# A change to a kernel

A Trainium2 kernel in raw Bass. Each change is traced through the code before it is run; then its result is given, and at the end why.

## The inputs

From the reference program:

~~~python
D_MODEL = 1024
BATCH = 1
SEQ = 256
DEPTH = 2
CHUNK = 64
POOL_WIDTH = D_MODEL // 4
POOL_WINDOWS = (2, 4, 8, 16)
POOL_GROUPS = len(POOL_WINDOWS)
POOL_GROUP_DIM = POOL_WIDTH // POOL_GROUPS
CONV_WIDTH = D_MODEL // 4
CONV_KERNEL = 31
ATTN_HEADS = 8
HEAD_DIM = 64
ATTN_WIDTH = ATTN_HEADS * HEAD_DIM
N_BRANCH = 3
Q_BLOCK = 128
D_FF = 2816
N_EXPERTS = 8
TOP_K = 2
D_FF_EXPERT = 3584
EPS = 1e-6
N_DENSE = (DEPTH + 1) // 2
N_MOE = DEPTH // 2
OFF_POOL = 0
OFF_CONV = OFF_POOL + POOL_WIDTH
OFF_Q = OFF_CONV + 2 * CONV_WIDTH
OFF_K = OFF_Q + ATTN_WIDTH
OFF_V = OFF_K + ATTN_WIDTH
OFF_F = OFF_V + ATTN_WIDTH
OFF_G = OFF_F + ATTN_HEADS
IN_COLS = OFF_G + N_BRANCH * D_MODEL
kernel_name = "hybrid_pool_conv_fox_moe_trunk"
_drawn_inputs = setup_inputs
def setup_inputs(seed: int = 0) -> dict:
    key = jax.random.key(seed)
    ks = jax.random.split(key, 32)
    L, D = DEPTH, D_MODEL
    nrm = lambda k, shape, fan_in: jax.random.normal(k, shape, jnp.float32) * (fan_in ** -0.5)
    gain = lambda k, shape: 1.0 + 0.05 * jax.random.normal(k, shape, jnp.float32)
    small = lambda k, shape: 0.02 * jax.random.normal(k, shape, jnp.float32)
    return {
        "x": jax.random.normal(ks[0], (BATCH, SEQ, D), jnp.float32),
        "g_mix": gain(ks[1], (L, D)),
        "w_in": nrm(ks[2], (L, D, IN_COLS), D),
        "b_gate": small(ks[3], (L, N_BRANCH * D)),
        "b_forget": jax.random.uniform(ks[4], (L, ATTN_HEADS), jnp.float32, 1.0, 6.0),
        "pool_w": nrm(ks[5], (L, POOL_GROUPS, POOL_GROUP_DIM, POOL_GROUP_DIM), POOL_GROUP_DIM),
        "pool_scale": gain(ks[6], (L, POOL_WIDTH)),
        "conv_w": nrm(ks[7], (L, CONV_KERNEL, CONV_WIDTH), CONV_KERNEL),
        "conv_b": small(ks[8], (L, CONV_WIDTH)),
        "conv_ln_g": gain(ks[9], (L, CONV_WIDTH)),
        "conv_ln_b": small(ks[10], (L, CONV_WIDTH)),
        "q_norm_g": gain(ks[11], (L, HEAD_DIM)),
        "k_norm_g": gain(ks[12], (L, HEAD_DIM)),
        "w_br_pool": nrm(ks[13], (L, POOL_WIDTH, D), POOL_WIDTH),
        "w_br_conv": nrm(ks[14], (L, CONV_WIDTH, D), CONV_WIDTH),
        "w_br_attn": nrm(ks[15], (L, ATTN_WIDTH, D), ATTN_WIDTH),
        "w_out": nrm(ks[16], (L, D, D), D),
        "g_ffn": gain(ks[17], (L, D)),
        "ffn_w1": nrm(ks[18], (N_DENSE, D, D_FF), D),
        "ffn_w3": nrm(ks[19], (N_DENSE, D, D_FF), D),
        "ffn_w2": nrm(ks[20], (N_DENSE, D_FF, D), D_FF),
        "router_w": nrm(ks[21], (N_MOE, D, N_EXPERTS), D),
        "exp_w1": nrm(ks[22], (N_MOE, N_EXPERTS, D, D_FF_EXPERT), D),
        "exp_w3": nrm(ks[23], (N_MOE, N_EXPERTS, D, D_FF_EXPERT), D),
        "exp_w2": nrm(ks[24], (N_MOE, N_EXPERTS, D_FF_EXPERT, D), D_FF_EXPERT),
    }
def setup_inputs(seed=0):
    import zlib
    import numpy as np
    out = dict(_drawn_inputs(seed))
    spreads = {}
    factors = {'b_gate': 2.678, 'conv_ln_b': 2.748, 'k_norm_g': 3.007}
    for name, (base, spread) in spreads.items():
        noise = np.random.default_rng([zlib.crc32(name.encode()), seed]).standard_normal(out[name].shape)
        drawn = base * np.exp(spread * noise) if base else spread * noise
        out[name] = __import__('jax').numpy.asarray(drawn.astype(out[name].dtype))
    for name, factor in factors.items():
        out[name] = (out[name] * factor).astype(out[name].dtype)
    return out
~~~

## The kernel

This version passes the check below. Parts that the changes do not touch are left out, as marked.

~~~python
from contextlib import ExitStack
import numpy as np
import concourse.bass as bass
from concourse import mybir
F32 = mybir.dt.float32
F32R = mybir.dt.float32r
I32 = mybir.dt.int32
U32 = mybir.dt.uint32
ALU = mybir.AluOpType
ACT = mybir.ActivationFunctionType
AX_X = mybir.AxisListType.X
P = 128
D = 1024
KC = D // P
S = 256
TT = S // P
DEPTH = 2
HEADS = 8
HD = 64
# ... lines 20 to 33 left out
C_IDENT, C_HALVES, C_UPTO, C_ONES, C_AFTER, C_BEFORE, C_MASK, C_IOTA, C_POOL = range(9)
# ... lines 35 to 65 left out
    columns = [OFF_CONV, OFF_CONV + 256, OFF_Q, OFF_Q + 256, OFF_K, OFF_K + 256, OFF_V, OFF_V + 256, OFF_POOL]
# ... lines 67 to 73 left out
def trunk(nc, xt, consts, params, w_in, w_br_pool, w_br_conv, w_br_attn, w_out,
          ffn_w1, ffn_w3, ffn_w2, exp_w1, exp_w3, exp_w2, out):
    with ExitStack() as ctx:
# ... lines 77 to 80 left out
        bank = [ctx.enter_context(nc.psum_tensor(f"bank{i}", [P, 512], F32)) for i in range(8)]
# ... lines 82 to 92 left out
        rt = sb("rt", [P, 512])
        rinv = sb("rinv", [P, 512])
        ones = sb("ones", [P, P])
        warm = sb("warm", [P, 1])
        f8 = rinv[0:8, S:2 * S]
        with ExitStack() as mix:
            def mb(name, shape, dt=F32):
                return mix.enter_context(nc.sbuf_tensor(name, shape, dt))
            fg = mb("fg", [P, 6, TT * HEADS])
            negmax = mb("negmax", [P, 2, 2])
            psum_ = mb("prob_sum", [P, 2, 2])
            pinv = mb("prob_inv", [P, 2, 2])
            half = mb("half_bias", [P, 24])
            yH = mb("y_high", [P, 8, S], F32R)
            yL = mb("y_low", [P, 8, S], F32R)
            gate = mb("gate", [P, 24, S])
            zp = mb("zp", [P, CONVC, PAD + S])
# ... lines 110 to 116 stand in the diff
        attn = rt[:, S:2 * S], rinv[:, S:2 * S]
        qk = hf
        qsq = gate[:, 20:24, :].rearrange("p a b -> p (a b)").rearrange("p (u n) -> p u n", u=2)
        pt_ = gate[:, 18:20, :]
        pooled = gate[:, 16:18, :]
        zero = sb("zero", [P, 512], F32R)
        sl = sb("sl", [P, 512])
        gu = sb("gu", [P, 512])
        sb("fill_g", [P, 16])
        gH = sb("g_high", [P, 512], F32R)
        gL = sb("g_low", [P, 512], F32R)
        htH = sb("ht_high", [P, TT, D], F32R)
        htL = sb("ht_low", [P, TT, D], F32R)
        sb("fill_hg", [P, 16])
        hgH = sb("hg_high", [P, KC, P], F32R)
        hgL = sb("hg_low", [P, KC, P], F32R)
        geH = sb("ge_high", [P, 512], F32R)
        geL = sb("ge_low", [P, 512], F32R)
        xacc = sb("xacc", [P, TT, D])
        ysb = sb("ysb", [P, D])
        permG = sb("perm_gated", [P, TT, P])
        permT = sb("perm_t", [P, S])
        perm = sb("perm", [P, TT, P], F32R)
        lg = sb("lg", [P, TT, 8])
        top = sb("top", [P, TT, 8])
        topi = sb("topi", [P, TT, 8], U32)
        topf = sb("topf", [P, TT, 8])
        wt = sb("wt", [P, 4, TT])
        pick = sb("pick", [P, 2, TT, 8])
        tmp8 = sb("tmp8", [P, TT, 8])
        cnt = sb("cnt", [P, 6, 8])
        over = sb("over", [P, EXTRA_JOBS, 8])
        jobs = sb("jobs", [P, 3, TT, 12])
        jobf = sb("jobf", [P, 16])
# ... lines 151 to 157 stand in the diff
            dve_step act_step wf_high wf_low zeros par_in tables ones_set f_raw f_copied d_y
            d_silu d_mult d_high d_low d_res
            r_logits r_lg r_exp r_pick r_rank fill fill_act
            m_zero m_silu m_mult m_t m_high m_low m_yout m_gather m_gout m_perm m_permt m_ptout
            m_comb m_add jobs_ready stored""".split()
        s = {n: sem(n) for n in names}
        x_in = [sem(f"x_in{m}") for m in range(4)]
        raw_in = [sem(f"raw_in{i}") for i in range(RAW)]
        def C(i, n=1):
            return cst[:, i:i + n, :].rearrange("p a b -> p (a b)")
        def A(l, i, n=1):
            return par[:, l, i:i + n]
        ident = C(C_IDENT)
        def fold(ap, k):
            return ap.rearrange("p (k n) -> p k n", k=k)
        def num(c, r):
            return c if isinstance(r, int) and r == 0 else r * RAW + c
        def unit_ready(eng, l, u):
            if UNIT_LAST[u]:
                eng.wait_ge(s["used"], BASE[l] + UNIT_PIECE[u] + 1)
            else:
                eng.wait_ge(s["unit_part"], PARTS * l + UNIT_LAST[:u + 1].count(False))
        def x_ready(eng, nn, m):
# ... lines 181 to 184 left out
            else:
                eng.wait_ge(s["unit_used_dve"], len(DVE_UNITS) * (nn // 2) + DVE_UNITS.index(33 + m) + 1)
# ... lines 187 to 190 left out
        def split_high(act, c, r=0):
# ... lines 192 to 194 left out
            nc.scalar.activation(wh[c % SPLIT][:], raw[c % RAW][:], ACT.Copy).then_inc(s["high_done"], 1)
        def split_low(dve, c, r=0):
            dve.wait_ge(s["high_done"], num(c + 1, r))
            nc.vector.tensor_tensor(wl[c % SPLIT][:], raw[c % RAW][:], wh[c % SPLIT][:].bitcast(F32),
                                    ALU.subtract).then_inc(s["split_done"], 1)
# ... lines 200 to 202 left out
        def products(pe, dst, terms, start=True, stop=True):
            for i, (lh, ll, rh, rl) in enumerate(terms):
# ... lines 205 to 210 left out
        def _(sp):
# ... lines 212 to 217 left out
            for l in range(DEPTH):
                for n, (src, k) in enumerate(pieces_of_mixer(l, w_in, w_br_pool, w_br_conv, w_br_attn, w_out)):
# ... lines 220 to 222 left out
                if l == 0:
                    load_piece(sp, DENSE0, 0, d1[:, :, 0:S], KC)
                    load_piece(sp, DENSE0 + 1, 0, d3[:, :, 0:S], KC)
                    with sp.Fori(0, (DENSE_BLOCKS - 1) // 2) as i:
                        for u in range(2):
                            c = DENSE0 + 2 + 3 * u
                            at = bass.ds(i * (2 * S) + (u + 1) * S, S)
                            load_piece(sp, c, i, d1[:, :, at], KC)
                            load_piece(sp, c + 1, i, d3[:, :, at], KC)
# ... lines 232 to 244 left out
                        load_piece(sp, c + u, r, e2[one, bass.ds(b + u, 1)].rearrange("e b p k n -> (e b p) k n"), 2)
                up(MOE0, j * EXP_BLOCKS, bass.ds(0, 512))
                with sp.Fori(0, EXP_BLOCKS - 1) as i:
                    r = j * EXP_BLOCKS + i
                    up(MOE0 + 4, r, bass.ds(i * 512 + 512, 512))
                    down(MOE0 + 8, r, i * 2)
                down(MOE0 + JOB_PIECES - 2, j * EXP_BLOCKS, 2 * (EXP_BLOCKS - 1))
            job(0, 0)
            sp.wait_ge(s["jobs_ready"], 1)
            njobs = sp.value_load(jobi[0:1, 12:13], min_val=EXPERTS, max_val=EXPERTS + EXTRA_JOBS)
            with sp.Fori(1, njobs) as j:
                job(j, sp.value_load(jobi[0:1, bass.ds(j, 1)], min_val=0, max_val=EXPERTS - 1))
            for q in range(4):
                sp.wait_ge(s["m_add"], njobs * 4 + (q + 1))
                t, c = q // 2, 512 * (q % 2)
                sp.dma_start(out[0, t * P:t * P + P, c:c + 512], xacc[:, t, c:c + 512]).then_inc(s["stored"], 16)
            sp.wait_ge(s["stored"], 64)
# ... lines 262 to 275 stand in the diff
                if m == 0:
                    nc.scalar.activation(warm[:], warm[:], ACT.Sqrt)
                x_ready(act, nn, m)
                nc.scalar.activation(hf[:, 2 * m:2 * m + 2, :], xT[:, 2 * m:2 * m + 2, :],
                                     ACT.Square).then_inc(s["squares"], 1)
            def norm(nn, ahead=()):
                act.wait_ge(s["norm_stats"], nn + 1)
                nc.scalar.activation(rt[:, 0:S], bank[3][:, 0:S], ACT.Sqrt, bias=A(0, A_EPS),
                                     scale=1.0 / D).then_inc(s["norm_root"], 1)
                for c in ahead[:1]:
                    split_high(act, c)
                for g in range(4):
                    act.wait_ge(s["norm_h"], 8 * nn + 2 * g + 2)
                    nc.scalar.activation(hH[:, 2 * g:2 * g + 2, :], hf[:, 2 * g:2 * g + 2, :],
                                         ACT.Copy).then_inc(s["h_high_done"], 1)
                for c in ahead[1:]:
                    split_high(act, c)
            def mixer(l):
# ... lines 294 to 298 left out
                act.wait_ge(s["f_soft"], 2 * l + 1)
                nc.scalar.activation(fg[:, 2, :], fg[:, 1, :], ACT.Exp, scale=-1.0).then_inc(s["act_step"], 1)
                act.wait_ge(s["act_step"], 2 * l + 1)
                nc.scalar.activation(fg[:, 3, :], fg[:, 2, :], ACT.Ln, bias=C(C_ONES)[:, 0:1]).then_inc(s["act_step"], 1)
                def gate_out(u):
# ... lines 304 to 307 left out
                                                   bias=half[:, g:g + 1], scale=0.5)
                    ins.then_inc(s["unit_used_act"], 1)
                def merged_high(m):
                    act.wait_ge(s["merged"], 4 * l + m + 1)
                    nc.scalar.activation(hH[:, 2 * m:2 * m + 2, :], hf[:, 2 * m:2 * m + 2, :], ACT.Copy,
                                         scale=0.5).then_inc(s["merged_high"], 1)
                for n in range(3, MIX_PIECES):
                    if 16 <= n <= 23:
                        h = n - 16
                        act.wait_ge(s["prob_t"], 8 * l + h + 1)
                        if h:
                            act.wait_ge(s["pv"], 8 * l + h)
                        nc.scalar.activation(probT[:], bank[6][:, 0:384], ACT.Copy).then_inc(s["prob_t_out"], 1)
                    if 14 <= n <= 21:
                        h = n - 14
                        act.wait_ge(s["max_done"], 2 * (8 * l + h) + 2)
                        for t, (a, z) in enumerate(((0, 128), (128, 384))):
# ... lines 325 to 330 stand in the diff
                    if n == 15:
                        act.wait_ge(s["y_full"], 2 * l + 1)
                        nc.scalar.activation(yH[:, 0:2, :], yf[:], ACT.Copy).then_inc(s["y_high_done"], 1)
                    if n >= 18 and n <= 24 and n % 2 == 0:
                        c = (n - 18) // 2
                        act.wait_ge(s["values_copied"], 4 * l + c + 1)
                        nc.scalar.activation(yH[:, 4 + c, :], attn[c % 2], ACT.Copy).then_inc(s["y_high_done"], 1)
                    if n == 20:
                        act.wait_ge(s["ln_zc"], 2 * l + 2)
                        nc.scalar.activation(cs[:], cv[:], ACT.Square).then_inc(s["ln_sq"], 1)
                    if n == 22:
                        act.wait_ge(s["ln_var"], l + 1)
                        nc.scalar.activation(rt[:, 0:S], bank[3][:, S:2 * S], ACT.Sqrt, bias=A(0, A_EPS),
                                             scale=1.0 / 256).then_inc(s["ln_root"], 1)
                    if n == 23:
                        act.wait_ge(s["ln_v"], 2 * l + 2)
                        nc.scalar.activation(cs[:], cv[:], ACT.Tanh, scale=0.5).then_inc(s["ln_th"], 1)
                    if n == 24:
                        act.wait_ge(s["y_full"], 2 * l + 2)
                        nc.scalar.activation(yH[:, 2:4, :], yf[:], ACT.Copy).then_inc(s["y_high_done"], 1)
# ... lines 351 to 356 left out
                        nc.scalar.activation(qsq[:, u % 2, :], bank[UNIT_BANK[u]][:], ACT.Square).then_inc(s["qk_sq"], 1)
                    split_high(act, b + n)
                    if n == 4:
                        unit_ready(act, l, 1)
                        nc.scalar.activation(cs[:].rearrange("p c t -> p (c t)"), bank[1][:], ACT.Tanh,
                                             scale=0.5).then_inc(s["unit_used_act"], 1)
                    if 6 <= n <= 9:
                        u = n - 4
                        act.wait_ge(s["qk_stats"], 4 * l + u - 1)
                        if u > P_Q:
                            act.wait_ge(s["unit_used_dve"], len(DVE_UNITS) * l + DVE_UNITS.index(u - 1) + 1)
                        q = u < P_K
                        nc.scalar.activation(rt[:], bank[6 + u % 2][:], ACT.Sqrt,
                                             bias=A(0, A_EPS64 if q else A_EPS),
                                             scale=1.0 if q else 1.0 / HD).then_inc(s["qk_root"], 1)
                    if 9 <= n <= 11:
                        u = n - 3
# ... lines 374 to 379 stand in the diff
                        c = (n - 17) // 2
                        act.wait_ge(s["pv"], 8 * l + 2 * c + 2)
                        if c >= 2:
                            act.wait_ge(s["y_low_done"], 6 * l + LOW_ORDER[4 + c - 2])
                        nc.scalar.activation(attn[c % 2], bank[7][:, 0:S], ACT.Copy).then_inc(s["values_copied"], 1)
                    if n == 26:
                        merged_high(0)
                        merged_high(1)
                squares(2 * l + 1, 0)
                squares(2 * l + 1, 1)
                if l == 0:
                    split_high(act, b + MIX_PIECES)
                squares(2 * l + 1, 2)
                if l == 0:
                    split_high(act, b + MIX_PIECES + 1)
                squares(2 * l + 1, 3)
            def dense():
                norm(1)
                def block_steps(par_, before):
# ... lines 399 to 401 left out
                    nc.scalar.activation(gH[:], gu[:], ACT.Copy).then_inc(s["d_high"], 1)
# ... lines 403 to 415 left out
            def experts():
# ... lines 417 to 419 left out
                for f in range(8):
                    act.wait_ge(s["fill"], f + 1)
                    dst = (htH if f < 4 else htL)[:, f % 4 // 2, 512 * (f % 2):512 * (f % 2) + 512]
                    nc.scalar.activation(dst, bank[f % 7][:], ACT.Copy).then_inc(s["fill_act"], 1)
                for f in range(8, 12):
                    act.wait_ge(s["fill"], f + 1)
                    dst = xacc[:, f % 4 // 2, 512 * (f % 2):512 * (f % 2) + 512]
                    nc.scalar.activation(dst, bank[f % 7][:], ACT.Copy).then_inc(s["fill_act"], 1)
# ... lines 428 to 430 left out
                def gather_out(g, count):
                    act.wait_ge(s["m_gather"], count + g + 1)
                    dst = (hgH if g < 2 else hgL)[:, 4 * (g % 2):4 * (g % 2) + 4, :]
                    nc.scalar.activation(dst, fold(bank[GATHER_BANKS[g]][:], 4), ACT.Copy).then_inc(s["m_gout"], 1)
                def y_out(j):
                    act.wait_ge(s["m_zero"], 1)
                    act.wait_ge(s["used"], j * JOB_PIECES + MOE0)
                    for h in range(2):
                        nc.scalar.activation(ysb[:, 512 * h:512 * h + 512], bank[2 + h][:], ACT.Copy).then_inc(s["m_yout"], 1)
                def t_high(count):
                    act.wait_ge(s["m_t"], count)
                    nc.scalar.activation(geH[:], bank[4][:], ACT.Copy).then_inc(s["m_high"], 1)
# ... lines 443 to 447 left out
                def job(j):
# ... lines 449 to 471 left out
                    nc.scalar.activation(permT[:], bank[1][:, 0:S], ACT.Copy).then_inc(s["m_ptout"], 1)
# ... lines 473 to 482 left out
            for l in range(DEPTH):
                nc.scalar.activation(half[:], A(l, A_BGATE, 24), ACT.Copy, scale=0.5).then_inc(s["wf_high"], 1)
                nc.scalar.activation(wfH[:], A(l, A_WF, SMALL), ACT.Copy).then_inc(s["wf_high"], 1)
# ... lines 486 to 488 left out
        def _(dve):
# ... lines 490 to 495 left out
            def norm(nn):
# ... lines 497 to 499 left out
                def low(g):
                    dve.wait_ge(s["h_high_done"], 4 * nn + g + 1)
                    nc.vector.tensor_tensor(hL[:, 2 * g:2 * g + 2, :], hf[:, 2 * g:2 * g + 2, :],
                                            hH[:, 2 * g:2 * g + 2, :].bitcast(F32),
                                            ALU.subtract).then_inc(s["h_low_done"], 1)
                for k in range(KC):
                    nc.vector.scalar_tensor_tensor(
                        out=hf[:, k, :], in0=xT[:, k, :], scalar=A(nn // 2, (A_GMIX, A_GFFN)[nn % 2] + k),
                        in1=rinv[:, 0:S], op0=ALU.mult, op1=ALU.mult).then_inc(s["norm_h"], 1)
# ... lines 509 to 511 left out
            def mixer(l):
# ... lines 513 to 524 left out
                dve.wait_ge(s["f_logits"], l + 1)
                step(nc.vector.tensor_tensor(
                    fg[:, 0, :].rearrange("p (t h) -> p t h", t=TT), bank[3][:, 256:272].rearrange("p (t h) -> p t h", t=TT),
                    A(l, A_BF, 8).unsqueeze(1).to_broadcast([P, TT, HEADS]), ALU.add))
                stepped()
                nc.vector.scalar_tensor_tensor(out=fg[:, 1, :], in0=fg[:, 0, :], scalar=-1.0, in1=fg[:, 0, :],
                                               op0=ALU.mult, op1=ALU.max).then_inc(s["f_soft"], 1)
                nc.vector.tensor_scalar(fg[:, 4, :], fg[:, 0, :], 0.0, None, ALU.min).then_inc(s["f_soft"], 1)
                taps = [(c, k) for k in range(TAPS) for c in range(CONVC)]
                tapped = [0]
                def run_taps(n):
                    for c, k in taps[tapped[0]:tapped[0] + n]:
                        tapped[0] += 1
                        w = A(l, A_CONVW + c * TAPS + k)
                        if k == 0:
                            step(nc.vector.tensor_scalar(cv[:, c, :], zp[:, c, 0:S], w, A(l, A_CONVB + c), ALU.mult, ALU.add))
                            continue
                        dve.wait_ge(s["dve_step"], steps[0] - (k < TAPS - 1))
                        ins = nc.vector.scalar_tensor_tensor(out=cv[:, c, :], in0=zp[:, c, k:k + S], scalar=w,
                                                             in1=cv[:, c, :], op0=ALU.mult, op1=ALU.add)
                        if k < TAPS - 1:
                            step(ins)
                        else:
                            ins.then_inc(s["ln_taps"], 1)
                def head_max(h):
                    dve.wait_ge(s["scores"], 8 * l + h + 1)
                    for t, (a, z) in enumerate(((0, 128), (128, 384))):
                        nc.vector.tensor_reduce(negmax[:, h % 2, t:t + 1], bank[4 + h % 2][:, a:z], AX_X, ALU.max,
                                                negate=True).then_inc(s["max_done"], 1)
                def head_norm(h):
# ... lines 555 to 557 left out
                    for t, (a, z) in enumerate(((0, 128), (128, 384))):
                        nc.vector.tensor_scalar(prob[:, h % 2, a:z], prob[:, h % 2, a:z], pinv[:, h % 2, t:t + 1],
                                                None, ALU.mult).then_inc(s["prob_done"], 1)
                def branch(u):
# ... lines 562 to 566 left out
                    ins = nc.vector.scalar_tensor_tensor(out=to, in0=g, scalar=1.0, in1=fold(bank[UNIT_BANK[u]][:], 2),
                                                         op0=ALU.add, op1=ALU.mult)
                    ins.then_inc(s["unit_used_dve"], 1)
                    if br:
                        dve.wait_ge(s["unit_used_dve"], len(DVE_UNITS) * l + DVE_UNITS.index(u) + 1)
                        ins = nc.vector.tensor_tensor(dst, dst, g, ALU.add)
# ... lines 573 to 576 left out
                def residual(u):
                    m = u - 33
                    unit_ready(dve, l, u)
                    nc.vector.tensor_tensor(xT[:, 2 * m:2 * m + 2, :], xT[:, 2 * m:2 * m + 2, :],
                                            fold(bank[UNIT_BANK[u]][:], 2), ALU.add).then_inc(s["unit_used_dve"], 1)
                def merged_low(m):
                    dve.wait_ge(s["merged_high"], 4 * l + m + 1)
                    nc.vector.scalar_tensor_tensor(
                        out=hL[:, 2 * m:2 * m + 2, :], in0=hf[:, 2 * m:2 * m + 2, :], scalar=0.5,
                        in1=hH[:, 2 * m:2 * m + 2, :].bitcast(F32), op0=ALU.mult,
                        op1=ALU.subtract).then_inc(s["merged_low"], 1)
                for n in range(3, MIX_PIECES):
# ... lines 589 to 592 left out
                    if n == 14:
                        dve.wait_ge(s["pool_lin"], l + 1)
                        for c in range(2):
                            ins = nc.vector.tensor_scalar(yf[:, c, :], bank[3][:, c * S:c * S + S], A(l, A_PSCALE + c),
                                                          None, ALU.mult)
                        ins.then_inc(s["y_full"], 1)
                    if n == 16:
                        dve.wait_ge(s["y_high_done"], 6 * l + 1)
                        nc.vector.tensor_tensor(yL[:, 0:2, :], yf[:], yH[:, 0:2, :].bitcast(F32),
                                                ALU.subtract).then_inc(s["y_low_done"], 1)
                    if n >= 19 and n <= 25 and n % 2 == 1:
                        c = (n - 19) // 2
                        dve.wait_ge(s["y_high_done"], 6 * l + HIGH_ORDER[4 + c])
                        nc.vector.tensor_tensor(yL[:, 4 + c, :], attn[c % 2], yH[:, 4 + c, :].bitcast(F32),
                                                ALU.subtract).then_inc(s["y_low_done"], 1)
                    if n == 19:
                        dve.wait_ge(s["ln_mean"], l + 1)
                        for c in range(CONVC):
                            nc.vector.scalar_tensor_tensor(out=cv[:, c, :], in0=bank[3][:, 0:S], scalar=-1.0 / 256,
                                                           in1=cv[:, c, :], op0=ALU.mult, op1=ALU.add).then_inc(s["ln_zc"], 1)
                    if n == 22:
# ... lines 614 to 616 left out
                        for c in range(CONVC):
                            step(nc.vector.scalar_tensor_tensor(out=cv[:, c, :], in0=cv[:, c, :], scalar=A(l, A_LNG + c),
                                                                in1=rinv[:, 0:S], op0=ALU.mult, op1=ALU.mult))
                        stepped()
                        for c in range(CONVC):
                            nc.vector.tensor_scalar(cv[:, c, :], cv[:, c, :], A(l, A_LNB + c), None,
                                                    ALU.add).then_inc(s["ln_v"], 1)
                    if n == 23:
                        dve.wait_ge(s["ln_th"], l + 1)
                        step(nc.vector.scalar_tensor_tensor(out=cs[:], in0=cs[:], scalar=1.0, in1=cv[:],
                                                            op0=ALU.add, op1=ALU.mult))
                        stepped()
                        nc.vector.tensor_scalar(yf[:], cs[:], 0.5, None, ALU.mult).then_inc(s["y_full"], 1)
                    if n == 24:
                        dve.wait_ge(s["y_high_done"], 6 * l + HIGH_ORDER[2])
                        nc.vector.tensor_tensor(yL[:, 2:4, :], yf[:], yH[:, 2:4, :].bitcast(F32),
                                                ALU.subtract).then_inc(s["y_low_done"], 1)
# ... lines 634 to 648 left out
                    split_low(dve, b + n)
                    if n == 4:
                        dve.wait_ge(s["unit_used_act"], len(ACT_UNITS) * l + 1)
                        step(nc.vector.tensor_scalar(cs[:], cs[:], 0.5, 0.5, ALU.mult, ALU.add))
                        stepped()
                        nc.vector.tensor_tensor(zp[:, :, PAD:], cs[:], fold(bank[0][:], 2),
                                                ALU.mult).then_inc(s["unit_used_dve"], 1)
                        dve.wait_ge(s["unit_used_dve"], len(DVE_UNITS) * l + 1)
                    if 6 <= n <= 9:
                        u = n - 4
                        dve.wait_ge(s["qk_root"], 4 * l + u - 1)
                        step(nc.vector.reciprocal(rinv[:], rt[:]))
                        stepped()
                        nc.vector.scalar_tensor_tensor(
                            out=qk[:, 2 * (u - 2):2 * (u - 2) + 2, :], in0=fold(bank[UNIT_BANK[u]][:], 2),
                            scalar=A(l, A_QG if u < P_K else A_KG), in1=fold(rinv[:], 2),
# ... lines 665 to 672 stand in the diff
                    run_taps(TAPS_AT.get(n, 0))
                residual(33)
                residual(34)
                if l == 0:
                    split_low(dve, b + MIX_PIECES)
                residual(35)
                if l == 0:
                    split_low(dve, b + MIX_PIECES + 1)
                residual(36)
                dve.wait_ge(s["unit_used_dve"], len(DVE_UNITS) * (l + 1))
            def dense():
                norm(1)
                nc.vector.memset(zero[:].bitcast(F32), 0.0).then_inc(s["zeros"], 1)
                def block_steps(par_, before):
                    dve.wait_ge(s["d_silu"], before + 1)
                    nc.vector.tensor_tensor(gu[:], sl[:], bank[2 + par_][:], ALU.mult).then_inc(s["d_mult"], 1)
                    dve.wait_ge(s["d_high"], before + 1)
                    nc.vector.tensor_tensor(gL[:], gu[:], gH[:].bitcast(F32), ALU.subtract).then_inc(s["d_low"], 1)
# ... lines 691 to 701 left out
                for m in range(4):
# ... lines 703 to 706 left out
                    nc.vector.tensor_tensor(xT[:, 2 * m:2 * m + 2, :], xT[:, 2 * m:2 * m + 2, :], fold(bank[4 + m][:], 2),
                                            ALU.add).then_inc(s["d_res"], 1)
                dve.wait_ge(s["d_res"], 4)
            def route():
                iota8 = C(C_IOTA)[:, 0:8]
# ... lines 712 to 717 left out
                step(nc.vector.tensor_copy(lg[:], bank[7][:, 0:16].rearrange("p (t e) -> p t e", t=TT)))
                stepped()
                for t in range(TT):
                    step(nc.vector.max(top[:, t, :], lg[:, t, :]))
                stepped()
                for t in range(TT):
                    step(nc.vector.max_index(topi[:, t, :], top[:, t, :], lg[:, t, :]))
                nc.vector.tensor_tensor(wt[:, 0, :], top[:, :, 1], top[:, :, 0], ALU.subtract).then_inc(s["r_lg"], 1)
# ... lines 726 to 728 left out
                for t in range(TT):
# ... lines 730 to 733 left out
                nc.vector.tensor_tensor(sel, pick[:, 0], pick[:, 1], ALU.add).then_inc(s["r_pick"], 1)
                split_low(dve, MOE0 + 1)
                dve.wait_ge(s["r_rank"], 1)
                nc.vector.tensor_copy(jobs[:, 1, :, 0:8], bank[7][:, 32:48].rearrange("p (t e) -> p t e", t=TT)).then_inc(s["tables"], 1)
# ... lines 738 to 740 left out
            def job_table():
                iota8 = C(C_IOTA)[:, 0:8]
                dve.wait_ge(s["r_exp"], 1)
                step(nc.vector.tensor_scalar(wt[:, 2, :], wt[:, 1, :], 1.0, None, ALU.add))
# ... lines 745 to 747 left out
                step(nc.vector.tensor_tensor(wt[:, 2, :], wt[:, 1, :], wt[:, 3, :], ALU.mult))
                stepped()
                for t in range(TT):
                    step(nc.vector.tensor_scalar(tmp8[:, t, :], pick[:, 1, t, :], wt[:, 2, t:t + 1], None, ALU.mult))
                stepped()
                for t in range(TT):
                    step(nc.vector.scalar_tensor_tensor(out=jobs[:, 2, t, 0:8], in0=pick[:, 0, t, :], scalar=wt[:, 3, t:t + 1],
                                                        in1=tmp8[:, t, :], op0=ALU.mult, op1=ALU.add))
                stepped()
                step(nc.vector.tensor_scalar(cnt[:, 1, :], cnt[:, 0, :], P + 0.5, None, ALU.is_gt))
                step(nc.vector.tensor_scalar(cnt[:, 4, :], iota8, -1.0, 16.0, ALU.mult, ALU.add))
                stepped()
                step(nc.vector.tensor_tensor(cnt[:, 2, :], cnt[:, 1, :], cnt[:, 4, :], ALU.mult))
                stepped()
                step(nc.vector.max(cnt[:, 3, :], cnt[:, 2, :]))
                step(nc.vector.tensor_reduce(cnt[:, 5, 0:1], cnt[:, 1, :], AX_X, ALU.add))
                stepped()
                for k in range(EXTRA_JOBS):
                    step(nc.vector.scalar_tensor_tensor(out=over[:, k, :], in0=cnt[:, 2, :], scalar=cnt[:, 3, k:k + 1],
                                                        in1=cnt[:, 1, :], op0=ALU.is_equal, op1=ALU.mult))
                stepped()
                for k in range(EXTRA_JOBS):
                    for q in range(3):
                        step(nc.vector.tensor_tensor(tmp8[:], jobs[:, q, :, 0:8],
                                                     over[:, k, :].unsqueeze(1).to_broadcast([P, TT, 8]), ALU.mult))
                        stepped()
                        step(nc.vector.tensor_reduce(jobs[:, q, :, 8 + k:9 + k], tmp8[:], AX_X, ALU.add))
                        stepped()
                step(nc.vector.tensor_scalar(jobs[:, 1, :, 8:8 + EXTRA_JOBS], jobs[:, 1, :, 8:8 + EXTRA_JOBS], -float(P), None, ALU.add))
                step(nc.vector.tensor_copy(jobf[:, 0:8], iota8))
                step(nc.vector.tensor_scalar(jobf[:, 8:8 + EXTRA_JOBS], cnt[:, 3, 0:EXTRA_JOBS], -1.0, 16.0, ALU.mult, ALU.add))
                step(nc.vector.tensor_scalar(jobf[:, 12:13], cnt[:, 5, 0:1], float(EXPERTS), None, ALU.add))
# ... lines 780 to 783 left out
            def make_perm(q, dst, j):
                for t in range(TT):
                    nc.vector.tensor_scalar(dst[:, t, :], C(C_IOTA), jobs[:, 1, t, bass.ds(j, 1)], jobs[:, q, t, bass.ds(j, 1)],
                                            ALU.is_equal, ALU.mult).then_inc(s["m_perm"], 1)
            def add_rows(count):
                for q, b in enumerate((4, 7, 5, 6)):
                    dve.wait_ge(s["m_comb"], count + q + 1)
                    dst = xacc[:, q // 2, 512 * (q % 2):512 * (q % 2) + 512]
                    nc.vector.tensor_tensor(dst, dst, bank[b][:], ALU.add).then_inc(s["m_add"], 1)
            def experts():
# ... lines 794 to 801 left out
                def mult(count, up_done):
                    dve.wait_ge(s["used"], up_done)
                    dve.wait_ge(s["m_silu"], count)
                    nc.vector.tensor_tensor(gu[:], sl[:], bank[1][:], ALU.mult).then_inc(s["m_mult"], 1)
                def t_low(count):
                    dve.wait_ge(s["m_high"], count)
                    nc.vector.tensor_tensor(geL[:], bank[4][:], geH[:].bitcast(F32), ALU.subtract).then_inc(s["m_low"], 1)
                def job(j):
# ... lines 810 to 812 left out
                    mult(r0 + 1, j * JOB_PIECES + (MOE0 + 4))
# ... lines 814 to 818 left out
                    with dve.Fori(0, EXP_BLOCKS - 1) as i:
# ... lines 820 to 825 left out
                        mult(r + 2, r * RAW + (MOE0 + 8))
# ... lines 827 to 840 left out
            for l in range(DEPTH):
                dve.wait_ge(s["wf_high"], 2 * l + 2)
                nc.vector.tensor_tensor(wfL[:], A(l, A_WF, SMALL), wfH[:].bitcast(F32), ALU.subtract).then_inc(s["wf_low"], 1)
# ... lines 844 to 846 left out
        def _(pe):
# ... lines 848 to 853 left out
            def small_h(dst, at, nn):
                terms = []
                for k in range(KC):
                    if k % 2 == 0:
                        pe.wait_ge(s["h_low_done"], 4 * nn + k // 2 + 1)
                    terms = [(wfH[:, at + 8 * k:at + 8 * k + P], wfL[:, at + 8 * k:at + 8 * k + P], hH[:, k, :], hL[:, k, :])]
                    ins = products(pe, dst, terms, start=k == 0, stop=k == KC - 1)
                ins.then_inc(s["f_raw"], 1)
            def small_turn(b, at, count, name):
                pe.wait_ge(s["f_copied"], count)
                for t in range(TT):
                    ins = pe.transpose(bank[b][:, at + 8 * t:at + 8 * t + 8], f8[:, t * P:t * P + P], C(C_IDENT)[0:8, 0:8])
                ins.then_inc(s[name], 1)
            def bank_free(l, u):
                v = UNIT_BEFORE[u]
                if v is not None:
                    who, name = (ACT_UNITS, "unit_used_act") if v in ACT_UNITS else (DVE_UNITS, "unit_used_dve")
                    pe.wait_ge(s[name], len(who) * l + who.index(v) + 1)
            def channel_unit(l, u, H, L, act_h, act_l, columns, between=None, before=None):
# ... lines 873 to 884 left out
                ins.then_inc(s["used" if UNIT_LAST[u] else "unit_part"], 1)
            def mixer(l):
# ... lines 887 to 889 left out
                def q_k_stats(u):
# ... lines 891 to 893 left out
                    pe.matmul(bank[6 + u % 2][:], C(C_HALVES), qsq[:, u % 2, :], start=True, stop=True).then_inc(s["qk_stats"], 1)
                def pool_means():
                    pe.wait_ge(s["unit_used_act"], len(ACT_UNITS) * l + 4)
                    pe.wait_ge(s["f_soft"], 2 * l + 2)
                    for c in range(2):
                        for g in range(2):
                            w = C_POOL + 3 * (2 * c + g)
                            lo = 128 * c + 64 * g
                            pe.matmul(bank[3][64 * g:64 * g + 64, c * S:c * S + S], pt_[:, 0, lo:lo + 64], C(w, 2),
                                      start=True, stop=False)
                            ins = pe.matmul(bank[3][64 * g:64 * g + 64, c * S + P:c * S + S], pt_[:, 1, lo:lo + 64], C(w + 2),
                                            start=False, stop=True)
                    ins.then_inc(s["pooled_ready"], 1)
                def pool_map():
                    pe.wait_ge(s["pool_in_ready"], l + 1)
                    for c in range(2):
                        ins = pe.matmul(bank[3][:, c * S:c * S + S], A(l, A_POOLW + P * c, P), pooled[:, c, :], start=True, stop=True)
                    ins.then_inc(s["pool_lin"], 1)
                def ln_sum(src, at, name):
# ... lines 913 to 932 stand in the diff
                        pe.wait_ge(s["prob_t_out"], 8 * l + h)
                    for t in range(3):
                        ins = pe.transpose(bank[6][:, t * P:t * P + P], prob[:, h % 2, t * P:t * P + P], ident)
                    ins.then_inc(s["prob_t"], 1)
                def head_values(h):
                    pe.wait_ge(s["prob_t_out"], 8 * l + h + 1)
                    if h >= 2 and h % 2 == 0:
                        pe.wait_ge(s["values_copied"], 4 * l + h // 2)
                    rows = slice(64 * (h % 2), 64 * (h % 2) + 64)
                    v = slice(HD * h, HD * h + HD)
                    pe.matmul(bank[7][rows, 0:S], vt[:, 0, v], probT[:, 0:S], start=True, stop=False)
                    pe.matmul(bank[7][rows, P:S], vt[:, 1, v], probT[:, S:S + P], start=False,
                              stop=True).then_inc(s["pv"], 1)
                for n in range(P_BRPOOL):
                    H, L = take_piece(pe, b + n)
                    if n in (P_V, P_V + 1, P_POOL):
                        bank_free(l, n)
                        for t in range(TT):
                            if t and n == P_V:
                                q_k_stats(n - 1)
                            ins = products(pe, bank[UNIT_BANK[n]][:, t * 256:t * 256 + 256], [
                                (hH[:, k, t * P:t * P + P], hL[:, k, t * P:t * P + P], H[:, k, :], L[:, k, :])
                                for k in range(KC)])
                        ins.then_inc(s["used"], 1)
                    else:
                        channel_unit(l, n, H, L, hH, hL, 0, (lambda: q_k_stats(n - 1)) if 3 <= n <= 5 else None)
                    if n == 0:
# ... lines 960 to 965 stand in the diff
                        pool_map()
                    if n == 15:
                        pe.wait_ge(s["y_full"], 2 * l + 1)
                        pe.wait_ge(s["ln_taps"], 2 * l + 2)
                        ln_sum(cv, 0, "ln_mean")
                    if n == 18:
                        pe.wait_ge(s["ln_sq"], l + 1)
                        ln_sum(cs, S, "ln_var")
                    if 10 <= n <= 17:
                        head_scores(n - 10)
                    if 12 <= n <= 19:
                        head_turn(n - 12)
                    if 13 <= n <= 20:
                        head_values(n - 13)
                u = 21
                for n in range(P_BRPOOL, P_OUT):
# ... lines 982 to 1036 left out
            def experts():
                small_h(bank[7][:, S:2 * S], 64, 3)
                for f in range(12):
# ... lines 1040 to 1045 left out
                    for k in range(4):
                        a = src[:, 4 * half_ + k, t * P:t * P + P]
                        ins = pe.transpose(bank[f % 7][:, k * P:k * P + P], a if f >= 8 else a.bitcast(F32), ident)
                    ins.then_inc(s["fill"], 1)
                pe.wait_ge(s["r_pick"], 1)
                sel = [jobs[:, 0, t, 0:8] for t in range(TT)]
                pe.matmul(bank[7][:, 32:40], C(C_BEFORE), sel[0], start=True, stop=True)
                pe.matmul(bank[7][:, 40:48], C(C_ONES), sel[0], start=True, stop=False)
                pe.matmul(bank[7][:, 40:48], C(C_BEFORE), sel[1], start=False, stop=True)
                pe.matmul(bank[7][:, 64:72], C(C_ONES), sel[0], start=True, stop=False)
                pe.matmul(bank[7][:, 64:72], C(C_ONES), sel[1], start=False, stop=True).then_inc(s["r_rank"], 1)
                def gather(g):
                    src = htH if g < 2 else htL
                    for k in range(4):
                        ch = 4 * (g % 2) + k
                        for t in range(TT):
                            ins = pe.matmul(bank[GATHER_BANKS[g]][:, k * P:k * P + P], src[:, t, ch * P:ch * P + P],
                                            perm[:, t, :], start=t == 0, stop=t == TT - 1)
# ... lines 1064 to 1071 left out
                def turn(count):
                    pe.wait_ge(s["m_mult"], count)
                    for k in range(4):
                        ins = pe.transpose(bank[4][:, k * P:k * P + P], gu[:, k * P:k * P + P], ident)
# ... lines 1076 to 1086 left out
                def combine(count):
                    for q, b in enumerate((4, 7, 5, 6)):
# ... lines 1089 to 1100 left out
                def job(j):
# ... lines 1102 to 1124 left out
                    for t in range(TT):
                        ins = pe.transpose(bank[1][:, t * P:t * P + P], permG[:, t, :], ident)
# ... lines 1127 to 1143 left out
    row, col = np.arange(P)[:, None], np.arange(P)[None, :]
# ... lines 1145 to 1155 left out
def layer_params(i, l):
    out = np.zeros((P, N_PARAM), np.float32)
    def put(at, a):
        out[:, at:at + a.shape[1]] = a
# ... lines 1160 to 1170 left out
    put(A_BF, np.broadcast_to(np.asarray(i["b_forget"][l])[None, :], (P, HEADS)))
    out[:, A_EPS] = EPS
    out[:, A_EPS64] = EPS * HD
    for g in range(4):
        lo, at = HD * (g % 2), A_POOLW + P * (g // 2) + HD * (g % 2)
        out[lo:lo + HD, at:at + HD] = i["pool_w"][l][g]
    put(A_WF, np.asarray(i["w_in"][l])[:, OFF_F:OFF_G].reshape(KC, P, HEADS).transpose(1, 0, 2).reshape(P, -1))
# ... lines 1178 to 1197 left out
~~~

## The check

Each version is built for the chip and then run in the instruction-level simulator with its race detector on. The run must end, and the outputs must be finite and agree with the reference within bounds. A version can fail by a data race, a semaphore race, a deadlock, NaN or inf, wrong values, a read of memory that it has not written, or a refusal by the build. The simulator fills memory that was never written with NaN and refuses most reads of bytes that still belong to an earlier tile.

## Change 1, to the kernel above

~~~diff
--- before.py
+++ after.py
@@ -110,7 +110,11 @@
             cv = mb("cv", [P, CONVC, S])
             cs = mb("cs", [P, CONVC, S])
             vt = mb("vt", [P, TT, 512])
-            decay = mb("decay", [P, 2, 3, P])
+            crow = mb("bias_rows", [64, 3 * P], F32R)
+            maskr = mb("mask_r", [P, P], F32R)
+            identr = mb("ident_r", [P, P], F32R)
+            nlf = mb("neg_log_forget", [P, TT, 64])
+            sel8 = mb("head_rows", [64, 8], F32R)
             prob = mb("prob", [P, 2, 384])
             probT = mb("probT", [P, 384])
         yf = cs
@@ -151,7 +155,7 @@
         jobi = sb("jobi", [P, 16], I32)
         names = """const_in high_done split_done used
             squares norm_stats norm_root norm_h h_high_done h_low_done norm_step
-            f_logits f_soft decay_in decays unit_part ln_taps unit_used_act unit_used_dve
+            f_logits f_soft nlf_zero nlf_in consts_r head_rows bias_sum bias_high bias_low unit_part ln_taps unit_used_act unit_used_dve
             qk_sq qk_stats qk_root pool_in_ready pooled_ready pool_lin
             y_full y_high_done y_low_done ln_mean ln_zc ln_sq ln_var ln_root ln_v ln_th
             scores max_done exp_done prob_done prob_t prob_t_out pv values_copied merged merged_high merged_low
@@ -262,14 +266,8 @@
         @block.gpsimd
         def _(pool):
             for l in range(DEPTH):
-                lf = fg[:, 5, :].rearrange("p (t h) -> p t h", t=TT)
-                pool.wait_ge(s["decay_in"], l + 1)
-                for h in range(HEADS):
-                    if h >= 2:
-                        pool.wait_ge(s["scores"], 8 * l + h - 1)
-                    for k, (m, tile) in enumerate(((C_UPTO, 0), (C_UPTO, 1), (C_ONES, 0))):
-                        nc.gpsimd.tensor_scalar(decay[:, h % 2, k, :], C(m), lf[:, tile, h:h + 1], None,
-                                                ALU.mult).then_inc(s["decays"], 1)
+                pool.wait_ge(s["f_soft"], 2 * l + 2)
+                nc.gpsimd.memset(nlf[:], 0.0).then_inc(s["nlf_zero"], 1)
         @block.scalar
         def _(act):
             def squares(nn, m):
@@ -325,6 +323,9 @@
                             nc.scalar.activation(prob[:, h % 2, a:z], bank[4 + h % 2][:, a:z], ACT.Exp,
                                                  bias=negmax[:, h % 2, t:t + 1],
                                                  accum_out=psum_[:, h % 2, t:t + 1]).then_inc(s["exp_done"], 1)
+                    if n == 5:
+                        nc.scalar.activation(identr[:], ident, ACT.Copy).then_inc(s["consts_r"], 1)
+                        nc.scalar.activation(maskr[:], C(C_MASK), ACT.Copy).then_inc(s["consts_r"], 1)
                     if n == 13:
                         act.wait_ge(s["pooled_ready"], l + 1)
                         nc.scalar.activation(pooled, fold(bank[3][:], 2), ACT.Copy).then_inc(s["pool_in_ready"], 1)
@@ -374,6 +375,9 @@
                         unit_ready(act, l, u)
                         dst = pt_ if u == P_POOL else vt[:, :, 256 * (u - P_V):256 * (u - P_V) + 256]
                         nc.scalar.activation(dst, fold(bank[UNIT_BANK[u]][:], 2), ACT.Copy).then_inc(s["unit_used_act"], 1)
+                    if n == 11:
+                        act.wait_ge(s["bias_sum"], l + 1)
+                        nc.scalar.activation(crow[:], bank[6][0:64, 0:384], ACT.Copy).then_inc(s["bias_high"], 1)
                     if 12 <= n <= 23:
                         gate_out(n - 3)
                     if n >= 17 and n <= 23 and n % 2 == 1:
@@ -665,8 +669,17 @@
                             op0=ALU.mult, op1=ALU.mult).then_inc(s["unit_used_dve"], 1)
                     if n == 7:
                         dve.wait_ge(s["act_step"], 2 * l + 2)
-                        nc.vector.tensor_tensor(fg[:, 5, :], fg[:, 4, :], fg[:, 3, :],
-                                                ALU.subtract).then_inc(s["decay_in"], 1)
+                        dve.wait_ge(s["nlf_zero"], l + 1)
+                        for at in (0, 32):
+                            nc.vector.tensor_tensor(nlf[:, :, at:at + 8], fg[:, 3, :].rearrange("p (t h) -> p t h", t=TT),
+                                                    fg[:, 4, :].rearrange("p (t h) -> p t h", t=TT),
+                                                    ALU.subtract).then_inc(s["nlf_in"], 1)
+                        nc.vector.tensor_tensor(sel8[:], ident[0:64, 0:8], ident[0:64, 32:40],
+                                                ALU.add).then_inc(s["head_rows"], 1)
+                    if n == 11:
+                        dve.wait_ge(s["bias_high"], l + 1)
+                        nc.vector.tensor_tensor(crow[32:64, :], bank[6][32:64, 0:384], crow[32:64, :].bitcast(F32),
+                                                ALU.subtract).then_inc(s["bias_low"], 1)
                     if n == 26:
                         merged_low(0)
                         merged_low(1)
@@ -913,20 +926,28 @@
                     for c in range(CONVC):
                         ins = pe.matmul(bank[3][:, at:at + S], C(C_ONES), src[:, c, :], start=c == 0, stop=c == 1)
                     ins.then_inc(s[name], 1)
+                def bias_sums():
+                    pe.wait_ge(s["nlf_in"], 2 * l + 2)
+                    pe.wait_ge(s["qk_root"], 4 * l + 3)
+                    pe.matmul(bank[6][0:64, 0:128], nlf[:, 0, :], C(C_UPTO), start=True, stop=True)
+                    pe.matmul(bank[6][0:64, 128:384], nlf[:, 0, :], C(C_UPTO, 2), start=True, stop=False)
+                    pe.matmul(bank[6][0:64, 256:384], nlf[:, 1, :], C(C_UPTO), start=False,
+                              stop=True).then_inc(s["bias_sum"], 1)
                 def head_scores(h):
-                    pe.wait_ge(s["decays"], 3 * (8 * l + h) + 3)
+                    if h == 0:
+                        pe.wait_ge(s["bias_low"], l + 1)
+                        pe.wait_ge(s["consts_r"], 2 * l + 2)
+                        pe.wait_ge(s["head_rows"], l + 1)
                     if h >= 2:
                         pe.wait_ge(s["exp_done"], 2 * (8 * l + h - 2) + 2)
                     B = bank[4 + h % 2]
                     rows = slice(64 * (h % 2), 64 * (h % 2) + 64)
                     q, k = qk[rows, h // 2, :], qk[rows, 4 + h // 2, :]
-                    pe.matmul(B[:, 0:128], q[:, 0:P], k[:, 0:P], start=True, stop=False)
-                    pe.matmul(B[:, 0:128], decay[:, h % 2, 0, :], C(C_AFTER), start=False, stop=False)
-                    pe.matmul(B[:, 0:128], ident, C(C_MASK), start=False, stop=True)
-                    pe.matmul(B[:, 128:384], q[:, P:S], k, start=True, stop=False)
-                    pe.matmul(B[:, 128:256], decay[:, h % 2, 2, :], C(C_AFTER), start=False, stop=False)
-                    pe.matmul(B[:, 128:384], decay[:, h % 2, 1, :], C(C_ONES, 2), start=False, stop=False)
-                    pe.matmul(B[:, 256:384], ident, C(C_MASK), start=False, stop=True).then_inc(s["scores"], 1)
+                    pe.matmul(B[:, 0:384], sel8[:, h:h + 1].to_broadcast([64, P]), crow[:], start=True, stop=False)
+                    pe.matmul(B[:, 0:128], identr[:], maskr[:], start=False, stop=False)
+                    pe.matmul(B[:, 256:384], identr[:], maskr[:], start=False, stop=False)
+                    pe.matmul(B[:, 0:128], q[:, 0:P], k[:, 0:P], start=False, stop=False)
+                    pe.matmul(B[:, 128:384], q[:, P:S], k, start=False, stop=True).then_inc(s["scores"], 1)
                 def head_turn(h):
                     pe.wait_ge(s["prob_done"], 2 * (8 * l + h) + 2)
                     if h >= 1:
@@ -960,6 +981,8 @@
                         if l == 0:
                             pe.wait_ge(s["const_in"], 16)
                         small_turn(3, S, l + 1, "f_logits")
+                    if n == 8:
+                        bias_sums()
                     if n == 9:
                         pool_means()
                     if n == 10:
~~~

### Trace

1. Hunks in order.
 - `decay` (3072 B a partition) goes. `crow` (1536), `maskr` (512), `identr` (512), `nlf` (512) and `sel8` (32) come: 3104 B, a growth of 32 B.
 - Semaphores `decay_in` and `decays` go; `nlf_zero nlf_in consts_r head_rows bias_sum bias_high bias_low` come.
 - Pool: sixteen products become one `memset(nlf)` per layer.
 - ACT n == 5: copies to `identr`, `maskr`. ACT n == 11: bank 6 rows 0:64 to `crow`.
 - DVE n == 7: two writes of `nlf`, one of `sel8`. DVE n == 11: `crow[32:64]` in place from bank 6.
 - PE: `bias_sums` into bank 6 at n == 8; `head_scores` rewritten in banks 4 and 5.

2. Algebra. Before, for query i and key j, the term was the sum of `lf[p]` for p ≤ i and p > j, which is cum[i] − cum[j]. Now `nlf = fg3 − fg4 = −lf`. `C_UPTO` = 2 and `C_ONES` = 3, so `C(C_UPTO, 2)` is UPTO then ONES. Bank 6 columns 0:128 hold −cum over tile 0. Columns 128:256 hold the same. Columns 256:384 hold the tile 0 total plus the tile 1 running sum. The scores layout is query tile 0 with keys 0:128, then query tile 1 with keys 0:256, so the columns match. cum[i] is constant over a row, and `Exp` with `negmax` followed by division by the sum removes it. The result is mathematically unchanged, provided the mask outweighs −cum[j].

3. Is the mask big enough? Masked keys formerly got no decay; now they get a positive −cum[j]. `b_forget` lies in 1..6, so each step adds a few tenths at most on average, near 100 over 256 keys. The value in `C_MASK` is in left-out lines. Any ordinary masking constant of thousands or more swallows this, and copying it through F32R only rounds it.

4. Selector. `ident[0:64, 0:8]` is one at row h, and `ident[0:64, 32:40]` is one at row 32+h. For h = 0, rows 0 and 32; for h = 5, rows 5 and 37; for h = 7, rows 7 and 39. `nlf` is written at 0:8 and 32:40, so bank 6 rows h and 32+h are equal. `crow` row h is the rounded value. Row 32+h becomes bank minus its own rounded value. High plus low is summed by the broadcast stationary, K = 64, M = 128, N = 384. Other rows are zero from the memset, not NaN. Rounding loss on values near 100 is of fp32 size, not of F32R size.

5. Accumulation bits. In `bias_sums` the second `start=True` clears bits over bank 6, quadrants 0 and 1. The Trainium skill's PSUM page says bits are cleared, not data, so columns 0:128 stay. The third matmul finds 256:384 set by the second, and adds. In `head_scores` the first matmul sets 0:384 in all four quadrants, and the four that follow add to 0:128, 256:384, 0:128 and 128:384. Every column holds a set bit. No second start occurs.

6. Row tiles in one bank. The selector uses rows 0:64 and, for odd h, q and k use rows 64:128. Could two row tiles write one bank together? Between them stand two K = 128 `identr` matmuls occupying every row group. The two q·k matmuls of one head share a row group. The next head's selector matmul goes to the other bank. Within one head, no pair of disjoint row tiles is adjacent in a bank.

7. `nlf` ordering. Pool waits `f_soft` ≥ 2l+2 (2, then 4). DVE waits `nlf_zero` ≥ l+1, writes, and increments `nlf_in` twice. PE waits 2l+2. Layer 1's memset follows DVE's wait on `f_logits` ≥ 2, which PE posts after layer 0's `bias_sums`. `fg[:, 3]` is covered by `act_step` ≥ 2l+2. `fg[:, 4]` is DVE's own earlier output; `nlf_zero` came after Pool saw its `f_soft`, so that read after write has a semaphore chain.

8. Constants. Did DVE ever wait for `cst` before reading `ident` at n == 7? PE waits `const_in` ≥ 16 before `small_turn`, which posts `f_logits`, and DVE waited `f_logits`. ACT at n == 5 follows `f_soft` and so inherits it. Both sources are covered.

9. Bank 6. `q_k_stats` uses bank 6 for u = 2 and 4. ACT's square roots count u = 2, 3, 4 as `qk_root` 4l+1, 4l+2, 4l+3, so the wait for 4l+3 covers the last reader. ACT waits `bias_sum`, and DVE waits `bias_high`, so the two reads do not meet. `head_turn(0)` overwrites bank 6 after `prob_done`, which follows scores(0), which waits `bias_low`. `UNIT_BANK` is left out; whether a unit at n = 9..11 sits in bank 6 cannot be seen. Units 9 onward overlap the head pipeline, which holds banks 4 to 7 from n = 13, with bank 3 in use by pooling.

10. Deadlock. PE at n == 8 needs DVE n == 7 and ACT n == 8. ACT n == 8 needs `unit_used_dve` for u = 3, from DVE n == 7. Neither needs PE past piece 8. PE at n == 10 needs `bias_low` from ACT and DVE n == 11. Their splits need piece slots freed by pieces already multiplied, since the products precede `head_scores`. The passing PE already runs `pool_map` at n == 10 before `head_scores(0)`, and that waits for `pool_in_ready` from ACT n == 13, so ACT passes n == 11 without scores(0). DVE would hang only if `head_max(0)` stood at or before n == 11; that line is left out, but ACT's `Exp` for h = 0 is at n == 14, and DVE's `pool_lin` wait, fed by the same PE step, is also at n == 14.

11. Removed waits. `decays` carried DVE progress only to n == 7. `bias_low` comes from DVE n == 11, later than the q and k writes at n = 6..9, so nothing weakens. For h ≥ 2, `exp_done` still guards the bank. Pool's old `scores` waits protected only `decay`.

12. Aliasing. Tensors after `mix` reuse its bytes. The new names lie about 52 to 55 KB in, while dense uses `zero` to `gL`, roughly the first 10 KB. The Pool memset of layer 1 therefore touches none of them. `permG`, `perm` and `lg` overlay `crow` and its neighbours, but are written after DVE has waited on `residual` units, which PE finishes after all heads.

13. Rewrites in layer 1. `identr`, `maskr`, `sel8` and `crow` are written again after PE's layer 0 heads, reached through the same residual and norm chain. Waits `2l + 2` and `l + 1` match two and one increments a layer.

14. Legality. Pool writes SBUF only. The DVE subtraction has one PSUM and one SBUF input, both at partition 32. `sel8`'s two inputs start at partition 0. Each matmul pairs equal dtypes, and every F32R operand is written as F32R. A zero-step stationary operand has a step inside the range on the TensorE page for Fast Weight Load; on an F32R-specific limit the Trainium skill does not say.

15. Weighing. No fault is established. The riskiest new access is DVE's and ACT's read of bank 6 at n == 11 between the statistics and the transposes; it is closed by `pe.wait_ge(s["qk_root"], 4 * l + 3)` before and `pe.wait_ge(s["bias_low"], l + 1)` after. The remaining doubts are the unseen place of `head_max`, `UNIT_BANK`, and the broadcast stationary. The forecast is a pass.

Verdict before the run: it passes the check (chance of passing: 84 in 100).

### Result

The version failed with a data race.

~~~text
PsumBankConflict: PSUM bank conflict (core 0): PE WRITE(bank5) and the earlier PE WRITE(bank5) both use PSUM bank 5, partitions 0-31, and nothing orders them: the earlier instruction is PE instruction #633 and engine PE is only synchronized with PE instructions through #529. PSUM collision: two Tensor Engine matmuls from different row tiles (stationary operands at SBUF partitions 0 and 64, tiling mode 64x128) write the same PSUM bank quadrant (partitions 0-127 and 0-127) without ordering. The PE array runs different row tiles of one tiling mode concurrently; on trn2 this is NRT error 1004 (PSUM_COLLISION) at 4 or more fp32 columns per matmul and silently wrong sums at 1-2 columns.
Prior Instruction I-3317 :  PE Matmult out=[dt.float32@bank5_set:[[512, 128], [1, 384]]] in=[dt.float32r@bias_rows_set:[[384, 64], [1, 384]], dt.float32r@head_rows_set+1:[[8, 64], [0, 128]]] start_tensor_calc=True stop_tensor_calc=False tile_size=(64, 128) tile_position=(0, 0) 
Current Instruction I-3320 :  PE Matmult out=[dt.float32@bank5_set:[[512, 128], [1, 128]]] in=[dt.float32@h_full_set+132096:[[2048, 64], [1, 128]], dt.float32@h_full_set+131072:[[2048, 64], [1, 128]]] start_tensor_calc=False stop_tensor_calc=False tile_size=(64, 128) tile_position=(64, 0) 
~~~

## Trying a fix

The message names two PE writes of bank 5. Instruction I-3317 (#633) is the selector matmul of an odd head: `crow[:]` and `sel8`, 64 rows at tile position (0, 0). I-3320 is `q[:, 0:P], k[:, 0:P]` on rows 64:128, tile position (64, 0). Step 6 took the two K = 128 mask matmuls between them for an ordering. They are not one: PE is synchronized only through #529. The change set this off by adding a 64-row selector at row 0; the old kernel's other score matmuls all used 128 rows. Even heads share row tile 0. A repair can order the pair or remove the second row tile. A 128-row selector needs no wait: `ident` gives `sel8` zeros in rows 64:128, and bank 6 still holds finite sums there from `q_k_stats(4)`, which `crow` can copy.

~~~diff
--- before.py
+++ after.py
@@ -111,9 +111,9 @@
             cs = mb("cs", [P, CONVC, S])
             vt = mb("vt", [P, TT, 512])
-            crow = mb("bias_rows", [64, 3 * P], F32R)
+            crow = mb("bias_rows", [P, 3 * P], F32R)
             maskr = mb("mask_r", [P, P], F32R)
             identr = mb("ident_r", [P, P], F32R)
             nlf = mb("neg_log_forget", [P, TT, 64])
-            sel8 = mb("head_rows", [64, 8], F32R)
+            sel8 = mb("head_rows", [P, 8], F32R)
             prob = mb("prob", [P, 2, 384])
             probT = mb("probT", [P, 384])
@@ -378,5 +378,5 @@
                     if n == 11:
                         act.wait_ge(s["bias_sum"], l + 1)
-                        nc.scalar.activation(crow[:], bank[6][0:64, 0:384], ACT.Copy).then_inc(s["bias_high"], 1)
+                        nc.scalar.activation(crow[:], bank[6][:, 0:384], ACT.Copy).then_inc(s["bias_high"], 1)
                     if 12 <= n <= 23:
                         gate_out(n - 3)
@@ -675,5 +675,5 @@
                                                     fg[:, 4, :].rearrange("p (t h) -> p t h", t=TT),
                                                     ALU.subtract).then_inc(s["nlf_in"], 1)
-                        nc.vector.tensor_tensor(sel8[:], ident[0:64, 0:8], ident[0:64, 32:40],
+                        nc.vector.tensor_tensor(sel8[:], ident[:, 0:8], ident[:, 32:40],
                                                 ALU.add).then_inc(s["head_rows"], 1)
                     if n == 11:
@@ -944,5 +944,5 @@
                     rows = slice(64 * (h % 2), 64 * (h % 2) + 64)
                     q, k = qk[rows, h // 2, :], qk[rows, 4 + h // 2, :]
-                    pe.matmul(B[:, 0:384], sel8[:, h:h + 1].to_broadcast([64, P]), crow[:], start=True, stop=False)
+                    pe.matmul(B[:, 0:384], sel8[:, h:h + 1].to_broadcast([P, P]), crow[:], start=True, stop=False)
                     pe.matmul(B[:, 0:128], identr[:], maskr[:], start=False, stop=False)
                     pe.matmul(B[:, 256:384], identr[:], maskr[:], start=False, stop=False)
~~~

The selector now fills all 128 rows, as the mask matmuls do, so each score bank sees only one 64-row tile position. Space per partition and semaphore counts stay the same. The new dependence is on rows 64:128 of bank 6: they must be written and finite, and they meet zeros in `sel8`. ACT already waited for those statistics before its square root. A later fault in other heads, layer 1 or the final values could still show, so some doubt remains. Chance of passing: 87 in 100.

The patched version passed the check.

The patched version passed, so it cures the fault: the selector is no longer a 64-row tile, and no wait is added or removed. It was not run on a chip. Rows 64:128 of `crow` now carry bank 6 leftovers, which must stay finite to vanish against the zeros in `sel8`. That `q_k_stats(4)` is their last writer is likely only, since `UNIT_BANK` is left out.

## Why change 1 failed

The deciding rule comes from the message: different row tiles of one tiling mode run concurrently, so two of them need ordering before they write one bank quadrant. The Trainium skill's PSUM page confirms that such writes collide on trn2. Before the change, q·k was the only short score matmul, and heads sharing a bank have the same parity, hence the same row tile. Whether two full-array matmuls between the pair prevent the collision on a chip was not run.

The trace in hindsight. Step 6 reached the right pair and dismissed it: "Between them stand two K = 128 `identr` matmuls occupying every row group." It assumed that intervening full-array matmuls order the row tiles around them. The synchronization of different row tiles of one tiling mode on one bank quadrant is left to software, and `head_scores` contains no wait between the selector and q·k. The printed `rows = slice(64 * (h % 2), ...)` beside the 64-row `crow` was enough to expose every odd head.

Step 15 therefore ranked the wrong access as riskiest; bank 6 at n == 11 was not what failed, and the patched version passed with a wider read of it. Step 1 miscounted: the removed Pool loops made three products for each of eight heads, which is 24 products a layer and not sixteen, without effect on the result.

To carry over. When a matmul with fewer than 128 contraction rows is added, in an accumulation group or not, compare its start partition with that of every other short matmul into the same bank and quadrant. Where the row tiles differ within one tiling mode, require a wait or an explicit drain between them, give them different banks or quadrants, or make one of them full height, and do not count full-array matmuls in between as a wait.
